# A change to a kernel

A Trainium2 kernel in Tile for eight cores. Each change is traced through the code before it is run; then its result is given, and at the end why.

## The inputs

From the reference program:

~~~python
D_MODEL = 1024
BATCH = 1
SEQ = 1024
DEPTH = 1
CHUNK = 64
Q_BLOCK = 128
SPARSE_Q_BLOCK = 64
D_MIX = D_MODEL
A_HEADS = 4
A_QK_DIM = 64
A_V_DIM = 2 * A_QK_DIM
A_WIDTH = A_HEADS * A_V_DIM
A_QK_WIDTH = A_HEADS * 2 * A_QK_DIM
B_HEADS = 8
B_HEAD_DIM = 64
B_WIDTH = B_HEADS * B_HEAD_DIM
IDX_HEADS = 4
IDX_DIM = 64
TOPK_MAX = 256
N_BUCKETS = 32
MAX_DISTANCE = 128
N_BIAS_HEADS = A_HEADS + B_HEADS
EPS = 1e-6
SPLIT_SIZES = (A_QK_WIDTH, A_QK_WIDTH, A_WIDTH, A_WIDTH,
               B_WIDTH, B_WIDTH, B_WIDTH, B_WIDTH,
               IDX_HEADS * IDX_DIM, IDX_DIM, IDX_HEADS)
D_IN_PROJ = sum(SPLIT_SIZES)
kernel_name = "hybrid_diffattn_dsa_streaming_block"
_drawn_inputs = setup_float32
def setup_float32(seed: int = 0) -> dict:
    key = jax.random.key(0)
    ks = jax.random.split(key, 12)
    f32 = jnp.float32
    x = jax.random.normal(ks[0], (BATCH, SEQ, D_MODEL), f32)
    norm_w = 1.0 + 0.01 * jax.random.normal(ks[1], (DEPTH, D_MODEL), f32)
    w_in = jax.random.normal(ks[2], (DEPTH, D_MODEL, D_IN_PROJ), f32) * D_MODEL ** -0.5
    w_out = jax.random.normal(ks[3], (DEPTH, D_MIX, D_MODEL), f32) * D_MIX ** -0.5
    lambda_q1 = 0.1 * jax.random.normal(ks[4], (DEPTH, A_QK_DIM), f32)
    lambda_k1 = 0.1 * jax.random.normal(ks[5], (DEPTH, A_QK_DIM), f32)
    lambda_q2 = 0.1 * jax.random.normal(ks[6], (DEPTH, A_QK_DIM), f32)
    lambda_k2 = 0.1 * jax.random.normal(ks[7], (DEPTH, A_QK_DIM), f32)
    subln_w = 1.0 + 0.01 * jax.random.normal(ks[8], (DEPTH, A_V_DIM), f32)
    rel_bias = 0.5 * jax.random.normal(ks[9], (N_BUCKETS, N_BIAS_HEADS), f32)
    final_norm_w = 1.0 + 0.01 * jax.random.normal(ks[10], (D_MODEL,), f32)
    return {"x": x, "norm_w": norm_w, "w_in": w_in, "w_out": w_out,
            "lambda_q1": lambda_q1, "lambda_k1": lambda_k1,
            "lambda_q2": lambda_q2, "lambda_k2": lambda_k2,
            "subln_w": subln_w, "rel_bias": rel_bias, "final_norm_w": final_norm_w}
def setup_float32(seed=0):
    import zlib
    import numpy as np
    out = dict(_drawn_inputs(seed))
    spreads = {}
    factors = {'norm_w': 6.452,
     'lambda_k1': 5.597,
     'lambda_q2': 5.953,
     'subln_w': 8.0,
     'final_norm_w': 5.843}
    for name, (base, spread) in spreads.items():
        noise = np.random.default_rng([zlib.crc32(name.encode()), seed]).standard_normal(out[name].shape)
        drawn = base * np.exp(spread * noise) if base else spread * noise
        out[name] = __import__('jax').numpy.asarray(drawn.astype(out[name].dtype))
    for name, factor in factors.items():
        out[name] = (out[name] * factor).astype(out[name].dtype)
    return out
def setup_inputs():
    return {k: jnp.asarray(v).astype(jnp.bfloat16) for k, v in setup_float32(0).items()}
~~~

## The kernel

This version passes the check below.

~~~python
from contextlib import ExitStack
import numpy as np
import ml_dtypes
import concourse.bass as bass
from concourse import mybir
from concourse.libnrt import PhysicalAddress
from concourse.replica_groups import get_dma_mask_from_physical, logical_to_physical_core_id
F32 = mybir.dt.float32
F16 = mybir.dt.float16
BF = mybir.dt.bfloat16
ACT = mybir.ActivationFunctionType
ALU = mybir.AluOpType
AX = mybir.AxisListType
GROUPS = [list(range(8))]
BUCKET_STEPS = [(-90, 14), (-63, 13), (-45, 12), (-31, 11), (-22, 10), (-15, 9), (-11, 8), (-7, 7), (-6, 6),
                (-5, 5), (-4, 4), (-3, 3), (-2, 2), (-1, 1), (0, 0), (1, 17), (2, 18), (3, 19), (4, 20), (5, 21),
                (6, 22), (7, 23), (8, 24), (12, 25), (16, 26), (23, 27), (32, 28), (46, 29), (64, 30), (91, 31)]
NEG = -60000.0
OFF = dict(aq=0, ak=512, av=1024, ag=1536, bq=2048, bk=2560, bv=3072, bg=3584, idx=4096)
ROUNDS = 7
SHR = 2.0 ** -40
TIE = 1e-30
def input_shard_spec():
    return {}
def _bucket_onehot():
    rel = np.arange(-255, 129)
    b = np.full(rel.shape, 15)
    for start, v in BUCKET_STEPS:
        b[rel >= start] = v
    e = np.zeros((32, rel.size), np.float32)
    e[b, np.arange(rel.size)] += 1.0
    e[15, :] -= 1.0
    return e.astype(ml_dtypes.bfloat16)
def _row_table():
    R = ROUNDS
    ulp = 2.0 ** -16
    steps = [65540]
    for _ in range(R):
        steps.append(-(-steps[-1] // 3))
    steps = steps[1:] + steps[-1:]
    tab = np.zeros((8, 128, 8 + 4 * R), np.float32)
    for c in range(8):
        for p in range(128):
            ext = c * 128 + 64 + (64 if p >= 64 else 0)
            if ext > 256:
                f = 256.0 / ext
                a, b = 1.01 * np.sqrt(f / (1 - f)), 1.01 * np.sqrt((1 - f) / f)
            else:
                a, b = 17.0, 0.5
            tab[c, p, 0:7] = (ext, -1.0 / ext, -(1 + 2e-6) / ext, 1.0 / (a + b), a / (a + b),
                              steps[0] * ulp + ulp / 4, 2 * steps[0] * ulp + ulp / 4)
    for r in range(R):
        tab[:, :, 8 + 4 * r:10 + 4 * r] = steps[r] * ulp
        for j in range(2):
            tab[:, :, 10 + 4 * r + j] = (j + 1) * (steps[r + 1] - steps[r]) * ulp
    return tab
def kernel(tc, ins, outs):
    nc = tc.nc
    V, S, G, T, D = nc.vector, nc.scalar, nc.gpsimd, nc.tensor, nc.sync
    x, w_in, w_out = ins["x"], ins["w_in"], ins["w_out"]
    out = outs[0]
    eye = np.eye(128, dtype=np.float32)
    c_idh = nc.inline_tensor(np.concatenate([eye, eye[::-1]], 1).astype(np.float16), "c_idh")
    c_oneh = nc.inline_tensor(_bucket_onehot(), "c_oneh")
    c_row = nc.inline_tensor(_row_table(), "c_row")
    c_iota = nc.inline_tensor(np.broadcast_to(np.arange(1024, dtype=np.float16), (128, 1024)).copy(), "c_iota")
    bias_dram = nc.dram_tensor("bias_scratch", [12, 384], F16)
    pid_s = nc.sync.partition_id()
    pid_t = nc.tensor.partition_id()
    wv = w_in[0].rearrange("(k p) e -> p k e", p=128)
    with tc.sbuf_pool(name="per", bufs=1) as per, tc.sbuf_pool(name="wk", bufs=2) as wk, \
            tc.sbuf_pool(name="sm", bufs=4) as sm:
        early = ExitStack()
        ps = early.enter_context(tc.psum_pool(name="ps", bufs=2))
        pt = early.enter_context(tc.psum_pool(name="pt", bufs=2))
        po = early.enter_context(tc.psum_pool(name="po", bufs=2))
        def P(shape, dt, name, tag=None):
            return per.tile(shape, dt, name=name, tag=tag or name)
        xown = P([128, 1024], BF, "xown")
        D.dma_start(out=xown[:], in_=x[0][bass.ds(pid_s * 128, 128), :])
        nwb = P([128, 1024], BF, "nwb", "g_nwb")
        D.dma_start(out=nwb[:], in_=ins["norm_w"][0].partition_broadcast(128))
        idhx = P([128, 256], F16, "idhx")
        D.dma_start(out=idhx[:], in_=c_idh[:, :])
        idh, exh = idhx[:, 0:128], idhx[:, 128:256]
        widx = P([128, 8, 324], BF, "widx", "g_widx")
        D.dma_start(out=widx[:, :, 256:324], in_=wv[:, :, 4352:4420])
        D.dma_start(out=widx[:, :, 0:256], in_=wv[:, :, 4096:4352])
        rowt = P([128, 8 + 4 * ROUNDS], F32, "rowt")
        D.dma_start(out=rowt[:], in_=c_row[bass.ds(pid_s, 1), :, :].rearrange("o p f -> (o p) f"))
        iota = P([128, 1024], F16, "iota")
        D.dma_start(out=iota[:], in_=c_iota[:, :])
        oneh = P([32, 384], BF, "oneh")
        D.dma_start(out=oneh[:], in_=c_oneh[:, :])
        relb = P([32, 12], BF, "relb")
        D.dma_start(out=relb[:], in_=ins["rel_bias"][:, :])
        wkq = P([128, 8, 256], BF, "wkq")
        for dst, off in ((0, OFF["bk"]), (64, OFF["ak"]), (128, OFF["bq"]), (192, OFF["aq"])):
            D.dma_start(out=wkq[:, :, dst:dst + 64], in_=wv[:, :, bass.ds(pid_s * 64 + off, 64)])
        mhalf = P([128, 8], F32, "mhalf")
        G.memset(mhalf[:], -0.5)
        kAll = P([128, 8, 1024], F16, "kAll", "g_kAll")
        qAll = P([128, 8, 128], F16, "qAll")
        QB = P([128, 4, 128], F16, "QB")
        V.memset(kAll[64:128], 0.0)
        V.memset(qAll[64:128], 0.0)
        V.memset(QB[64:128], 0.0)
        pb = po.tile([128, 512], F32, name="o")
        T.matmul(pb[0:12, 0:384], lhsT=relb[:], rhs=oneh[:], start=True, stop=True)
        bsb = P([12, 384], F16, "bsb")
        S.copy(out=bsb[:], in_=pb[0:12, 0:384])
        D.dma_start(out=bias_dram[:, :], in_=bsb[:])
        junk = wk.tile([128, 1024], BF, name="junk")
        r_ = P([128, 1], F32, "r_")
        S.activation(out=junk[:], in_=xown[:], func=ACT.Square, accum_out=r_[:])
        V.tensor_scalar(out=r_[:], in0=r_[:], scalar1=1.0 / 1024, scalar2=1e-6, op0=ALU.mult, op1=ALU.add)
        G.tensor_tensor(out=r_[:], in0=r_[:], in1=mhalf[:, 0:1], op=ALU.pow)
        h32 = P([128, 1024], F32, "h32", "g_h32")
        hhi = P([128, 1024], F16, "hhi", "g_hhi")
        hlo = P([128, 1024], F16, "hlo", "g_hlo")
        hT = P([128, 8, 128], F16, "hT")
        lT = P([128, 8, 128], F16, "lT", "g_lT")
        tph = pt.tile([128, 8, 128], F16, name="tp", tag="t")
        tpl = pt.tile([128, 8, 128], F16, name="tp", tag="t")
        for n in range(2):
            sl = slice(n * 512, (n + 1) * 512)
            V.scalar_tensor_tensor(out=h32[:, sl], in0=xown[:, sl], scalar=r_[:], in1=nwb[:, sl], op0=ALU.mult, op1=ALU.mult)
            S.copy(out=hhi[:, sl], in_=h32[:, sl])
            for k in range(n * 4, n * 4 + 4):
                T.transpose(tph[:, k, :], hhi[:, k * 128:(k + 1) * 128], idh)
            V.tensor_tensor(out=hlo[:, sl], in0=h32[:, sl], in1=hhi[:, sl], op=ALU.subtract)
            V.tensor_copy(out=hT[:, n * 4:n * 4 + 4, :], in_=tph[:, n * 4:n * 4 + 4, :])
            for k in range(n * 4, n * 4 + 4):
                T.transpose(tpl[:, k, :], hlo[:, k * 128:(k + 1) * 128], idh)
            S.copy(out=lT[:, n * 4:n * 4 + 4, :], in_=tpl[:, n * 4:n * 4 + 4, :])
        kp = po.tile([128, 512], F32, name="o")
        for g, src in enumerate((hT, lT)):
            for k in range(8):
                T.matmul(kp[:, 0:68], lhsT=src[:, k, :], rhs=widx[:, k, 256:324], start=(g == 0 and k == 0), stop=(g == 1 and k == 7))
        khl = P([128, 128], F16, "khl")
        iw = P([128, 4], F32, "iw")
        S.copy(out=khl[:, 0:64], in_=kp[:, 0:64])
        V.tensor_tensor(out=khl[:, 64:128], in0=kp[:, 0:64], in1=khl[:, 0:64], op=ALU.subtract)
        V.tensor_copy(out=iw[:], in_=kp[:, 64:68])
        tpk = pt.tile([128, 8, 128], F16, name="tp", tag="t")
        T.transpose(tpk[:, 0, :], khl[:], idh)
        kidx = P([128, 128], F16, "kidx")
        V.tensor_copy(out=kidx[:], in_=tpk[:, 0, :])
        KA3 = P([128, 8, 128], F16, "KA")
        KA = KA3[:].rearrange("p r f -> p (r f)")
        hA, hB = P([128, 8, 512], F16, "hA"), P([128, 8, 512], F16, "hB")
        with tc.collective(replica_groups=GROUPS, shared_outs=[KA3[:], hA[:], hB[:]], sems=3) as cc:
            ra, rb, rc = cc.sems
            ib = cc.remote_dma_broadcast_einops(hA[:], hT[:, 0:4, :].rearrange("p k q -> p (k q)"), remote_sem=rb, repeat="R p f -> S p R f")
            ia = cc.remote_dma_broadcast_einops(KA3[:], kidx[:], remote_sem=ra, repeat="R p f -> S p R f")
            ic = cc.remote_dma_broadcast_einops(hB[:], hT[:, 4:8, :].rearrange("p k q -> p (k q)"), remote_sem=rc, repeat="R p f -> S p R f")
            cc.wait_inc(rb, ib, acquire=[hA[:]])
            cc.wait_inc(ra, ia, acquire=[KA3[:]])
            cc.wait_inc(rc, ic, acquire=[hB[:]])
        hv = [t_[:].rearrange("p r (k q) -> p r k q", k=4) for t_ in (hA, hB)]
        wo = P([128, 8, 1024], BF, "wo")
        wvg = P([128, 8, 320], BF, "wvg")
        G.tensor_copy(out=wvg[:, 0, 0:1], in_=hB[:, 0, 0:1])
        for dst, n, off in ((0, 128, (pid_s // 2) * 128 + OFF["av"]), (128, 64, pid_s * 64 + OFF["bv"]),
                            (192, 64, pid_s * 64 + OFF["ag"]), (256, 64, pid_s * 64 + OFF["bg"])):
            D.dma_start(out=wvg[:, :, dst:dst + n], in_=wv[:, :, bass.ds(off, n)])
        hank = P([128, 256], F16, "hank")
        src = bias_dram[bass.ds(pid_s // 2, 1), :]
        D.dma_start(out=hank[:], in_=bass.AP(src.tensor, src.offset, [[1, 128], [1, 256]]))
        G.memset(hank[64:128, 192:256], NEG)
        bd = bias_dram[:, :]
        hankB = P([128, 8, 256], F16, "hankB")
        D.dma_start(out=hankB[:], in_=bass.AP(bd.tensor, 4 * 384, [[1, 128], [384, 8], [1, 256]]))
        lamt = P([128, 4, 64], BF, "lamt")
        subw = P([128, 128], BF, "subw")
        fnw = P([128, 1024], BF, "fnw")
        G.tensor_copy(out=subw[:, 0:1], in_=hB[:, 0, 0:1])
        G.tensor_copy(out=fnw[:, 0:1], in_=hB[:, 0, 0:1])
        G.tensor_copy(out=wo[:, 0, 0:1], in_=hB[:, 0, 0:1])
        D.dma_start(out=subw[:], in_=ins["subln_w"][0].partition_broadcast(128))
        D.dma_start(out=wo[:], in_=w_out[0].rearrange("(k p) e -> p k e", p=128))
        D.dma_start(out=fnw[:], in_=ins["final_norm_w"][:].partition_broadcast(128))
        qp = po.tile([128, 512], F32, name="o")
        for g, src in enumerate((hT, lT)):
            for k in range(8):
                T.matmul(qp[:, 0:256], lhsT=src[:, k, :], rhs=widx[:, k, 0:256], start=(g == 0 and k == 0), stop=(g == 1 and k == 7))
        qd = P([128, 4, 128], F16, "qd")
        ql = P([128, 4, 64], F16, "ql")
        q3 = qp[:, 0:256].rearrange("p (h d) -> p h d", h=4)
        S.copy(out=qd[:, :, 0:64], in_=q3)
        S.copy(out=qd[:, :, 64:128], in_=q3)
        V.tensor_tensor(out=ql[:], in0=q3, in1=qd[:, :, 0:64], op=ALU.subtract)
        tpq = pt.tile([128, 8, 128], F16, name="tp", tag="t")
        for h in range(4):
            T.transpose(tpq[:, h, :], qd[:, h, :], idh)
            T.transpose(tpq[0:64, 4 + h, :], ql[:, h, :], idh)
        QA = P([128, 4, 128], F16, "QA")
        V.tensor_copy(out=QA[:], in_=tpq[:, 0:4, :])
        S.copy(out=QB[0:64], in_=tpq[0:64, 4:8, :])
        ext = P([128, 1], F32, "ext")
        V.scalar_tensor_tensor(out=ext[:], in0=khl[:, 0:1], scalar=0.0, in1=rowt[:, 0:1], op0=ALU.mult, op1=ALU.add)
        pen = P([128, 1024], F32, "pen")
        V.tensor_scalar(out=pen[:], in0=iota[:], scalar1=ext[:], scalar2=-1e30, op0=ALU.is_ge, op1=ALU.mult)
        alw = P([128, 1024], BF, "alw")
        V.tensor_scalar(out=alw[:], in0=iota[:], scalar1=ext[:], scalar2=None, op0=ALU.is_lt)
        kk = P([128, 3], F32, "kk")
        G.memset(kk[:, 0:1], 768.0)
        G.memset(kk[:, 1:2], 512.0)
        G.memset(kk[:, 2:3], 768.0)
        E_ = mybir.EngineType
        main = ExitStack()
        main.enter_context(tc.manual_schedule(engines={E_.PE, E_.DVE, E_.Activation}))
        sc = P([128, 1024], F32, "sc", "g_sc")
        eq = P([128, 1024], F16, "eq", "g_hhi")
        s1, s2 = P([128, 2], F32, "s1"), P([128, 2], F32, "s2")
        qT, kT = P([128, 1024], F16, "qT"), P([128, 1024], F16, "kT")
        lps, pks = [], []
        def score_mm(g):
            n, h = g // 4, g % 4
            sl = slice(n * 512, (n + 1) * 512)
            lp = po.tile([128, 512], F32, name="o") if h % 2 else pt.tile([128, 512], F32, name="tp", tag="t")
            T.matmul(lp[:], lhsT=QA[:, h, :], rhs=KA[:, sl], start=True, stop=False)
            T.matmul(lp[:], lhsT=QB[:, h, :], rhs=KA[:, sl], start=False, stop=True)
            lps.append(lp)
        def score_acc(g):
            n, h = g // 4, g % 4
            sl = slice(n * 512, (n + 1) * 512)
            rl = wk.tile([128, 512], F32, name="rl", bufs=3)
            S.activation(out=rl[:], in_=lps[g][:], func=ACT.Relu)
            V.scalar_tensor_tensor(out=sc[:, sl], in0=rl[:], scalar=iw[:, h:h + 1], in1=(sc if h else pen)[:, sl], op0=ALU.mult, op1=ALU.add)
        def score_stats(n):
            sl = slice(n * 512, (n + 1) * 512)
            scm = wk.tile([128, 512], F32, name="rl", bufs=3)
            V.scalar_tensor_tensor(out=scm[:], in0=sc[:, sl], scalar=1.0, in1=alw[:, sl], op0=ALU.mult, op1=ALU.mult, accum_out=s1[:, n:n + 1])
            junk = wk.tile([128, 1024], BF, name="junk")
            S.activation(out=junk[:, 0:512], in_=scm[:], func=ACT.Square, accum_out=s2[:, n:n + 1])
            (V if n else G).tensor_scalar(out=eq[:, sl], in0=sc[:, sl], scalar1=0.0, scalar2=None, op0=ALU.is_equal)
        def kq_mm(i):
            if i % 16 == 0:
                pks.append(ps.tile([128, 1024], F32, name="s"))
            n, k, c0 = i % 16 // 8, i % 8, i // 16 * 128
            T.matmul(pks[-1][:, n * 512:(n + 1) * 512], lhsT=wkq[:, k, c0:c0 + 128], rhs=hv[k // 4][:, n * 4:n * 4 + 4, k % 4, :], start=(k == 0), stop=(k == 7))
        for g in range(8):
            score_mm(g)
            if g >= 3:
                kq_mm(2 * (g - 3))
                kq_mm(2 * (g - 3) + 1)
            score_acc(g)
            if g % 4 == 3:
                score_stats(g // 4)
        for i in range(10, 32):
            kq_mm(i)
        S.copy(out=kT[:], in_=pks[0][:])
        with tc.collective(replica_groups=GROUPS, shared_outs=[kAll[0:64]], sems=1) as cc:
            (ra,) = cc.sems
            ia = cc.remote_dma_broadcast_einops(kAll[0:64], kT[0:64, :], remote_sem=ra, repeat="R p f -> S p R f")
            cc.wait_inc(ra, ia, acquire=[kAll[0:64]])
        mu, ve, isd, off = (P([128, 1], F32, n_) for n_ in ("mu", "ve", "isd", "off"))
        cj = P([128, 1024], F16, "cj")
        zr = P([128, 1024], F16, "zr", "g_hlo")
        low = P([128, 1024], F32, "low", "g_h32")
        scp = P([128, 1024], F32, "scp")
        u = P([128, 1024], F16, "u")
        cc2, bb, tp_, tq = (P([128, 2], F32, n_) for n_ in ("cc2", "bb", "tp_", "tq"))
        nb = P([128, 1], F32, "nb")
        def scan(q):
            sl = slice(q * 256, (q + 1) * 256)
            V.tensor_tensor_scan(out=zr[:, sl], data0=eq[:, sl], data1=eq[:, sl], initial=zr[:, q * 256 - 1:q * 256] if q else 0.0,
                                 op0=ALU.add, op1=ALU.bypass)
        V.tensor_scalar(out=mu[:], in0=s1[:, 0:1], scalar1=s1[:, 1:2], scalar2=rowt[:, 1:2], op0=ALU.add, op1=ALU.mult)
        V.tensor_scalar(out=ve[:], in0=s2[:, 0:1], scalar1=s2[:, 1:2], scalar2=rowt[:, 2:3], op0=ALU.add, op1=ALU.mult)
        V.scalar_tensor_tensor(out=ve[:], in0=mu[:], scalar=mu[:], in1=ve[:], op0=ALU.mult, op1=ALU.add)
        V.tensor_scalar(out=ve[:], in0=ve[:], scalar1=-1.0, scalar2=1e-30, op0=ALU.mult, op1=ALU.max)
        G.tensor_tensor(out=isd[:], in0=ve[:], in1=mhalf[:, 0:1], op=ALU.pow)
        G.tensor_scalar(out=scp[:], in0=sc[:], scalar1=SHR, scalar2=0.0, op0=ALU.mult, op1=ALU.add)
        scan(0)
        V.tensor_scalar(out=isd[:], in0=isd[:], scalar1=rowt[:, 3:4], scalar2=None, op0=ALU.mult)
        V.scalar_tensor_tensor(out=off[:], in0=mu[:], scalar=isd[:], in1=rowt[:, 4:5], op0=ALU.mult, op1=ALU.add)
        scan(1)
        S.activation(out=u[:], in_=sc[:], func=ACT.Relu, scale=isd[:], bias=off[:])
        S.activation(out=qT[:], in_=pks[1][:], func=ACT.Copy, scale=0.125)
        with tc.collective(replica_groups=GROUPS, shared_outs=[qAll[0:64]], sems=1) as cc:
            (rb,) = cc.sems
            ib = cc.remote_dma_broadcast_einops(qAll[0:64], qT[0:64, :].rearrange("p (s f) -> p s f", s=8), remote_sem=rb, rearrange="R p S f -> S p R f")
            cc.wait_inc(rb, ib, acquire=[qAll[0:64]])
        early.close()
        late = ExitStack()
        ps = late.enter_context(tc.psum_pool(name="ps2", bufs=3))
        pt = late.enter_context(tc.psum_pool(name="pt2", bufs=2))
        tcs = [rowt[:, 5:7]]
        def probe(r, on_act):
            a = tcs[-1]
            V.tensor_scalar(out=cj[:], in0=u[:], scalar1=a[:, 0:1], scalar2=None, op0=ALU.is_lt, op1=ALU.add, accum_out=cc2[:, 0:1])
            if on_act:
                jk = wk.tile([128, 1024], BF, name="junk")
                S.activation(out=jk[:], in_=u[:], func=ACT.Sign, bias=a[:, 1:2], scale=-1.0, accum_out=cc2[:, 1:2])
            else:
                V.tensor_scalar(out=cj[:], in0=u[:], scalar1=a[:, 1:2], scalar2=None, op0=ALU.is_lt, op1=ALU.add, accum_out=cc2[:, 1:2])
            V.tensor_tensor(out=tp_[:], in0=a, in1=rowt[:, 10 + 4 * r:12 + 4 * r], op=ALU.add)
        def step(r, on_act):
            V.scalar_tensor_tensor(out=bb[:], in0=cc2[:], scalar=1.0, in1=kk[:, 0:2] if on_act else kk[:, 0:3:2], op0=ALU.mult, op1=ALU.is_le, accum_out=nb[:])
            V.scalar_tensor_tensor(out=tq[:], in0=rowt[:, 8 + 4 * r:10 + 4 * r], scalar=nb[:], in1=tp_[:], op0=ALU.mult, op1=ALU.add)
            tcs.append(tq[:])
        chi, need, nd, ex, thr = (P([128, 1], F32, n_) for n_ in ("chi", "need", "nd", "ex", "thr"))
        m8, sel8 = P([128, 8], F32, "m8"), P([128, 8], F32, "sel8")
        msk = P([128, 1024], BF, "msk")
        def tie_break():
            G.tensor_scalar(out=low[:], in0=zr[:], scalar1=-TIE, scalar2=0.0, op0=ALU.mult, op1=ALU.add)
            G.tensor_tensor(out=scp[:], in0=scp[:], in1=low[:], op=ALU.add)
        def last_keys():
            jk = wk.tile([128, 1024], BF, name="junk")
            S.activation(out=jk[:], in_=u[:], func=ACT.Sign, bias=tq[:, 0:1], scale=-1.0, accum_out=chi[:])
            V.scalar_tensor_tensor(out=low[:], in0=u[:], scalar=tq[:, 0:1], in1=scp[:], op0=ALU.is_ge, op1=ALU.subtract, reverse1=True)
            V.max(out=m8[:], in_=low[:])
            V.tensor_scalar(out=need[:], in0=chi[:], scalar1=0.5, scalar2=-257.0, op0=ALU.mult, op1=ALU.add)
            V.tensor_scalar(out=nd[:], in0=need[:], scalar1=7.0, scalar2=0.0, op0=ALU.min, op1=ALU.max)
            V.tensor_tensor(out=ex[:], in0=nd[:], in1=need[:], op=ALU.subtract)
            V.scalar_tensor_tensor(out=sel8[:], in0=iota[:, 0:8], scalar=nd[:], in1=m8[:], op0=ALU.is_equal, op1=ALU.mult, accum_out=thr[:])
            V.tensor_scalar(out=ex[:], in0=ex[:], scalar1=TIE, scalar2=None, op0=ALU.mult)
            V.tensor_scalar(out=thr[:], in0=thr[:], scalar1=ex[:], scalar2=-1e17, op0=ALU.add, op1=ALU.max)
            for n in range(2):
                sl = slice(n * 512, (n + 1) * 512)
                V.tensor_scalar(out=msk[:, sl], in0=scp[:, sl], scalar1=thr[:], scalar2=NEG, op0=ALU.is_lt, op1=ALU.mult)
        vv = P([128, 8, 128], F16, "vv")
        vB = P([128, 8, 64], F16, "vB")
        sendA = P([128, 8, 256], F16, "sendA")
        pvs, ths = [None] * 4, [None] * 4
        def v_mm(w):
            pvs[w] = ps.tile([128, 1024], F32, name="s")
            for i in range(2):
                for k in range(8):
                    T.matmul(pvs[w][:, i * 512:i * 512 + 320], lhsT=hv[k // 4][:, 2 * w + i, k % 4, :], rhs=wvg[:, k, :], start=(k == 0), stop=(k == 7))
        def v_out(w):
            p3 = pvs[w][:].rearrange("p (a f) -> p a f", a=2)
            tt = slice(2 * w, 2 * w + 2)
            ths[w] = sm.tile([128, 2, 128], F16, name="th")
            S.copy(out=vv[:, tt, :], in_=p3[:, :, 0:128])
            S.copy(out=vB[:, tt, :], in_=p3[:, :, 128:192])
            S.activation(out=ths[w][:], in_=p3[:, :, 192:320], func=ACT.Tanh, scale=0.5)
        def v_gate(w):
            p3 = pvs[w][:].rearrange("p (a f) -> p a f", a=2)
            V.scalar_tensor_tensor(out=sendA[:, 2 * w:2 * w + 2, 128:256], in0=ths[w][:], scalar=1.0, in1=p3[:, :, 192:320], op0=ALU.add, op1=ALU.mult)
        asp, anm, asu, apr, atp, apT, aop = ([None] * 8 for _ in range(7))
        def a_s(i):
            w = (i + 1) * 128
            sp = asp[i] = ps.tile([128, 1024], F32, name="s")
            b0 = max(0, (i - 1) * 128)
            for c0 in range(0, w, 512):
                c1 = min(w, c0 + 512)
                a0, a1 = max(b0, c0), min(w, c1)
                T.matmul(sp[:, c0:c1], lhsT=qT[64:128, i * 128:(i + 1) * 128], rhs=kT[64:128, c0:c1], start=True, stop=a1 <= a0)
                if a1 > a0:
                    h0 = a0 - (i - 1) * 128
                    T.matmul(sp[:, a0:a1], lhsT=exh, rhs=hank[:, h0:h0 + a1 - a0], start=False, stop=True)
        def a_n(i):
            anm[i] = sm.tile([128, 1], F32, name="nm")
            V.tensor_reduce(out=anm[i][:], in_=asp[i][:, 0:(i + 1) * 128], axis=AX.X, op=ALU.max, negate=True)
        def a_e(i):
            apr[i] = wk.tile([128, 1024], F16, name="pr")
            asu[i] = sm.tile([128, 1], F32, name="su")
            S.activation(out=apr[i][:, 0:(i + 1) * 128], in_=asp[i][:, 0:(i + 1) * 128], func=ACT.Exp, bias=anm[i][:], accum_out=asu[i][:])
        def a_t(i):
            atp[i] = pt.tile([128, 8, 128], F16, name="tp", tag="t")
            for j in range(i + 1):
                T.transpose(atp[i][:, j, :], apr[i][:, j * 128:(j + 1) * 128], idh)
        def a_c(i):
            apT[i] = wk.tile([128, 8, 128], F16, name="pT")
            S.copy(out=apT[i][:, 0:i + 1, :], in_=atp[i][:, 0:i + 1, :])
        def a_v(i):
            aop[i] = pt.tile([128, 512], F32, name="op", tag="t")
            for j in range(i + 1):
                T.matmul(aop[i][:, 0:128], lhsT=apT[i][:, j, :], rhs=vv[:, j, :], start=(j == 0), stop=(j == i))
        def a_o(i):
            rs = sm.tile([128, 1], F32, name="rs")
            V.reciprocal(out=rs[:], in_=asu[i][:])
            V.tensor_scalar(out=sendA[:, i, 0:128], in0=aop[i][:, 0:128], scalar1=rs[:], scalar2=None, op0=ALU.mult)
        vAll = P([128, 8, 512], F16, "vAll")
        lpr, lsum, lexp, nlam = P([128, 2, 64], F32, "lpr"), P([128, 2], F32, "lsum"), P([128, 2], F32, "lexp"), P([128, 1], F32, "nlam")
        v_mm(0)
        a_s(0)
        a_s(1)
        probe(0, True)
        scan(2)
        step(0, True)
        v_out(0)
        v_mm(1)
        probe(1, True)
        scan(3)
        tie_break()
        step(1, True)
        a_n(0)
        a_n(1)
        a_e(0)
        a_e(1)
        a_t(0)
        a_s(2)
        probe(2, True)
        v_gate(0)
        step(2, True)
        v_out(1)
        a_c(0)
        a_t(1)
        a_v(0)
        a_s(3)
        v_mm(2)
        probe(3, True)
        a_n(2)
        step(3, True)
        a_c(1)
        a_e(2)
        a_o(0)
        a_v(1)
        a_t(2)
        probe(4, False)
        a_n(3)
        a_o(1)
        v_gate(1)
        step(4, False)
        a_c(2)
        a_e(3)
        v_out(2)
        a_v(2)
        a_t(3)
        a_s(4)
        v_mm(3)
        probe(5, False)
        v_gate(2)
        a_n(4)
        step(5, False)
        a_c(3)
        a_e(4)
        v_out(3)
        a_v(3)
        a_t(4)
        a_s(5)
        with tc.collective(replica_groups=GROUPS, shared_outs=[vAll[:]], sems=1) as cc:
            (ra,) = cc.sems
            ia = cc.remote_dma_broadcast_einops(vAll[:], vB[:].rearrange("p t f -> p (t f)"), remote_sem=ra, repeat="R p f -> S p R f")
            cc.wait_inc(ra, ia, acquire=[vAll[:]])
        probe(6, False)
        a_o(2)
        a_n(5)
        step(6, False)
        a_s(6)
        a_c(4)
        a_e(5)
        a_v(4)
        a_t(5)
        v_gate(3)
        a_o(3)
        last_keys()
        G.tensor_copy(out=lamt[:, :, 0:1], in_=tq[:, 0:1].unsqueeze(2).to_broadcast([128, 4, 1]))
        for i, nme in enumerate(("lambda_q1", "lambda_k1", "lambda_q2", "lambda_k2")):
            D.dma_start(out=lamt[:, i, :], in_=ins[nme][0].partition_broadcast(128))
        G.tensor_tensor(out=lpr[:], in0=lamt[:, 0::2, :], in1=lamt[:, 1::2, :], op=ALU.mult)
        sw = P([128, 128], F32, "sw")
        G.tensor_scalar(out=sw[:], in0=subw[:], scalar1=0.4, scalar2=0.0, op0=ALU.mult, op1=ALU.add)
        a_n(6)
        a_e(6)
        a_c(5)
        a_v(5)
        a_s(7)
        a_o(4)
        a_n(7)
        a_e(7)
        a_t(6)
        a_c(6)
        a_v(6)
        a_o(5)
        a_t(7)
        a_c(7)
        a_v(7)
        V.tensor_reduce(out=lsum[:], in_=lpr[:], axis=AX.X, op=ALU.add)
        S.activation(out=lexp[:], in_=lsum[:], func=ACT.Exp)
        V.tensor_scalar(out=nlam[:], in0=lexp[:, 1:2], scalar1=lexp[:, 0:1], scalar2=-0.2, op0=ALU.subtract, op1=ALU.add)
        mixA, mixB = P([128, 4, 128], F16, "mixA"), P([128, 8, 64], F16, "mixB")
        mT = P([128, 8, 128], F16, "mT")
        ad, asq = P([128, 4, 128], F32, "ad", "g_lT"), P([128, 4, 128], F32, "asq", "g_nwb")
        ams, gs = P([128, 4], F32, "ams"), P([128, 4, 128], F32, "gs", "g_hhi")
        sps, nms, sus, rss, prs, tps, pTs, ops = ([None] * 8 for _ in range(8))
        yps = []
        def b_scores(h):
            sp = sps[h] = ps.tile([128, 1024], F32, name="s")
            for n in range(2):
                T.matmul(sp[:, n * 512:(n + 1) * 512], lhsT=qAll[:, h, :], rhs=kAll[:, h, n * 512:(n + 1) * 512], start=True, stop=False)
            for w_ in range(2):
                T.matmul(sp[:, bass.ds(((pid_t + 7 + w_) % 8) * 128, 128)], lhsT=exh, rhs=hankB[:, h, w_ * 128:(w_ + 1) * 128], start=False, stop=False)
        def b_mask(h):
            for n in range(2):
                T.matmul(sps[h][:, n * 512:(n + 1) * 512], lhsT=idh, rhs=msk[:, n * 512:(n + 1) * 512], start=False, stop=True)
        def b_max(h):
            nms[h] = sm.tile([128, 1], F32, name="nm")
            V.tensor_reduce(out=nms[h][:], in_=sps[h][:], axis=AX.X, op=ALU.max, negate=True)
        def b_exp(h):
            prs[h] = wk.tile([128, 1024], F16, name="pr")
            sus[h] = sm.tile([128, 1], F32, name="su")
            S.activation(out=prs[h][:], in_=sps[h][:], func=ACT.Exp, bias=nms[h][:], accum_out=sus[h][:])
        def b_transpose(h):
            tps[h] = pt.tile([128, 8, 128], F16, name="tp", tag="t")
            for j in range(8):
                T.transpose(tps[h][:, j, :], prs[h][:, j * 128:(j + 1) * 128], idh)
        def b_copy(h):
            pTs[h] = wk.tile([128, 8, 128], F16, name="pT")
            (V.tensor_copy if h in (2, 5, 6, 7) else S.copy)(out=pTs[h][:], in_=tps[h][:])
        def b_values(h):
            ops[h] = pt.tile([128, 512], F32, name="op", tag="t")
            for j in range(8):
                T.matmul(ops[h][:, 0:64], lhsT=pTs[h][:, j, :], rhs=vAll[:, h, j * 64:(j + 1) * 64], start=(j == 0), stop=(j == 7))
        def b_out(h):
            rs = sm.tile([128, 1], F32, name="rs")
            V.reciprocal(out=rs[:], in_=sus[h][:])
            if h < 4:
                V.tensor_scalar(out=mixB[:, h, :], in0=ops[h][:, 0:64], scalar1=rs[:], scalar2=None, op0=ALU.mult)
            else:
                V.scalar_tensor_tensor(out=mixB[:, h, :], in0=ops[h][:, 0:64], scalar=rs[:], in1=recvA[:, h, 192:256], op0=ALU.mult, op1=ALU.mult)
        def project(n, k):
            for k_ in k:
                T.matmul(yps[0][:, n * 512:(n + 1) * 512], lhsT=mT[:, k_, :], rhs=wo[:, k_, n * 512:(n + 1) * 512], start=False, stop=(k_ == 7))
        def turn(src, k0, n):
            t_ = ps.tile([128, 8, 128], F16, name="s")
            for j in range(n):
                T.transpose(t_[:, j, :], src[:, j * 128:(j + 1) * 128], idh)
            return t_
        def turned(t_, k0, n, scale):
            S.activation(out=mT[:, k0:k0 + n, :], in_=t_[:, 0:n, :], func=ACT.Copy, scale=scale)
        mixBf = mixB[:].rearrange("p a b -> p (a b)")
        mixAf = mixA[:].rearrange("p a b -> p (a b)")
        def combine(step):
            if step == 1:
                V.tensor_reduce(out=ams[:], in_=asq[:], axis=AX.X, op=ALU.add)
                V.tensor_scalar(out=ams[:], in0=ams[:], scalar1=1.0 / 128, scalar2=1e-6, op0=ALU.mult, op1=ALU.add)
                G.tensor_tensor(out=ams[:], in0=ams[:], in1=mhalf[:, 0:4], op=ALU.pow)
                G.tensor_tensor(out=gs[:], in0=gs[:], in1=ad[:], op=ALU.mult)
            if step == 3:
                V.tensor_tensor(out=mixA[:], in0=gs[:], in1=ams[:].unsqueeze(2).to_broadcast([128, 4, 128]), op=ALU.mult)
        yss = P([128, 2], F32, "yss")
        z = P([128, 1024], F32, "z", "g_sc")
        yo = P([128, 1024], BF, "yo", "g_hlo")
        ynr = P([128, 1], F32, "ynr")
        for h in range(3):
            b_scores(h)
        a_o(6)
        a_o(7)
        recvA = P([128, 8, 256], F16, "recvA", "g_widx")
        with tc.collective(replica_groups=GROUPS, shared_outs=[recvA[:]], sems=1) as cc:
            (ra,) = cc.sems
            ia = cc.remote_dma_broadcast_einops(recvA[:], sendA[:], remote_sem=ra, rearrange="R p S f -> S p R f")
            cc.wait_inc(ra, ia, acquire=[recvA[:]])
        G.tensor_scalar(out=ad[:], in0=recvA[:, 1::2, 0:128], scalar1=nlam[:], scalar2=0.0, op0=ALU.mult, op1=ALU.add)
        G.tensor_tensor(out=ad[:], in0=ad[:], in1=recvA[:, 0::2, 0:128], op=ALU.add)
        G.tensor_tensor(out=asq[:], in0=ad[:], in1=ad[:], op=ALU.mult)
        for a in range(4):
            G.tensor_tensor(out=gs[:, a, :].rearrange("p (a b) -> p a b", a=2), in0=recvA[:, 2 * a:2 * a + 2, 128:192],
                            in1=sw[:].rearrange("p (a b) -> p a b", a=2), op=ALU.mult)
        for h in range(3):
            b_mask(h)
            b_max(h)
            if h < 2:
                b_exp(h)
        b_transpose(0)
        for h in range(8):
            b_copy(h)
            if h + 2 < 8:
                b_exp(h + 2)
            if h + 3 < 8:
                b_scores(h + 3)
                b_mask(h + 3)
                b_max(h + 3)
            if h == 5:
                yps.append(ps.tile([128, 1024], F32, name="s"))
                for n in range(2):
                    T.matmul(yps[0][:, n * 512:(n + 1) * 512], lhsT=idh, rhs=xown[:, n * 512:(n + 1) * 512], start=True, stop=False)
            if h in (6, 7):
                project(h - 6, range(0, 4))
            if h == 7:
                project(0, range(4, 6))
            b_values(h)
            b_out(h)
            if h + 1 < 8:
                b_transpose(h + 1)
            combine(h)
            if h == 4:
                V.tensor_tensor(out=mixB[:, 0:4, :], in0=mixB[:, 0:4, :], in1=recvA[:, 0:4, 192:256], op=ALU.mult)
            if h == 5:
                tA = turn(mixAf, 0, 4)
                turned(tA, 0, 4, 1.0)
            if h == 6:
                tB = turn(mixBf, 4, 2)
                turned(tB, 4, 2, 0.5)
        project(1, range(4, 6))
        tB = turn(mixBf[:, 256:512], 6, 2)
        turned(tB, 6, 2, 0.5)
        for n in range(2):
            project(n, range(6, 8))
        yp = yps[0]
        for n in range(2):
            sl = slice(n * 512, (n + 1) * 512)
            junk = wk.tile([128, 1024], BF, name="junk")
            S.activation(out=junk[:, 0:512], in_=yp[:, sl], func=ACT.Square, accum_out=yss[:, n:n + 1])
            V.tensor_tensor(out=z[:, sl], in0=yp[:, sl], in1=fnw[:, sl], op=ALU.mult)
        V.tensor_scalar(out=ynr[:], in0=yss[:, 0:1], scalar1=yss[:, 1:2], scalar2=1.0 / 1024, op0=ALU.add, op1=ALU.mult)
        V.tensor_scalar(out=ynr[:], in0=ynr[:], scalar1=1e-6, scalar2=None, op0=ALU.add)
        G.tensor_tensor(out=ynr[:], in0=ynr[:], in1=mhalf[:, 0:1], op=ALU.pow)
        S.activation(out=yo[:, 512:1024], in_=z[:, 512:1024], func=ACT.Copy, scale=ynr[:])
        V.tensor_scalar(out=yo[:, 0:512], in0=z[:, 0:512], scalar1=ynr[:], scalar2=None, op0=ALU.mult)
        main.close()
        late.close()
        fin = P([128, 8, 1024], BF, "fin", "g_kAll")
        with tc.collective(replica_groups=GROUPS, shared_outs=[fin[:]], sems=2) as cc:
            ra, rb = cc.sems
            for arm in tc.SwitchCoreId([mybir.EngineType.Pool, mybir.EngineType.SP]):
                rank = arm.logical % 8
                node = arm.pa.node_id
                cores = [logical_to_physical_core_id(arm.logical - rank + r, node) for r in range(8)]
                masks = [get_dma_mask_from_physical(cores[r], cores[0]) for r in range(8)]
                near = [r for r in range(1, 8) if masks[r].bit_count() == 16]
                far = [r for r in range(1, 8) if r not in near]
                if rank:
                    root = PhysicalAddress.from_phys(cores[0], node_id=node)
                    cc.remote_dma(fin[:, rank, :], yo[:], remote_sem=ra if rank in near else rb, pid=root.pnc, routing_id=root.rid, dma_engine_mask=masks[rank])
                    continue
                cc.wait_entry_barrier(synchronizes=[fin[:]])
                D.dma_start(out=out[0, 0:128, :], in_=yo[:])
                for sem, ranks in ((ra, near), (rb, far)):
                    if ranks:
                        cc.wait_inc(sem, sum(masks[r].bit_count() for r in ranks), acquire=[fin[:, r, :] for r in ranks])
                    for r in ranks:
                        D.dma_start(out=out[0, r * 128:(r + 1) * 128, :], in_=fin[:, r, :])
~~~

## The check

Each version is built for the chip and then run in the instruction-level simulator with its race detector on. The run must end, and the outputs must be finite and agree with the reference within bounds. A version can fail by a data race, a semaphore race, a deadlock, NaN or inf, wrong values, a read of memory that it has not written, or a refusal by the build. The simulator fills memory that was never written with NaN and refuses most reads of bytes that still belong to an earlier tile. Tile gives a tile its slot at its first write; tiles of one tag take their slots in the order in which the code first writes them, while other ready work may be reordered; a deadlock over slots is found when the kernel is built.

## Change 1, to the kernel above

~~~diff
--- before.py
+++ after.py
@@ -70,10 +70,9 @@
     wv = w_in[0].rearrange("(k p) e -> p k e", p=128)
     with tc.sbuf_pool(name="per", bufs=1) as per, tc.sbuf_pool(name="wk", bufs=2) as wk, \
             tc.sbuf_pool(name="sm", bufs=4) as sm:
-        early = ExitStack()
-        ps = early.enter_context(tc.psum_pool(name="ps", bufs=2))
-        pt = early.enter_context(tc.psum_pool(name="pt", bufs=2))
-        po = early.enter_context(tc.psum_pool(name="po", bufs=2))
+        late = ExitStack()
+        ps = late.enter_context(tc.psum_pool(name="ps", bufs=3))
+        pt = late.enter_context(tc.psum_pool(name="pt", bufs=2))
         def P(shape, dt, name, tag=None):
             return per.tile(shape, dt, name=name, tag=tag or name)
         xown = P([128, 1024], BF, "xown")
@@ -102,10 +101,9 @@
         kAll = P([128, 8, 1024], F16, "kAll", "g_kAll")
         qAll = P([128, 8, 128], F16, "qAll")
         QB = P([128, 4, 128], F16, "QB")
-        V.memset(kAll[64:128], 0.0)
         V.memset(qAll[64:128], 0.0)
         V.memset(QB[64:128], 0.0)
-        pb = po.tile([128, 512], F32, name="o")
+        pb = ps.tile([128, 512], F32, name="s")
         T.matmul(pb[0:12, 0:384], lhsT=relb[:], rhs=oneh[:], start=True, stop=True)
         bsb = P([12, 384], F16, "bsb")
         S.copy(out=bsb[:], in_=pb[0:12, 0:384])
@@ -115,6 +113,8 @@
         S.activation(out=junk[:], in_=xown[:], func=ACT.Square, accum_out=r_[:])
         V.tensor_scalar(out=r_[:], in0=r_[:], scalar1=1.0 / 1024, scalar2=1e-6, op0=ALU.mult, op1=ALU.add)
         G.tensor_tensor(out=r_[:], in0=r_[:], in1=mhalf[:, 0:1], op=ALU.pow)
+        for j in range(8):
+            G.memset(kAll[64:128, j, :], 0.0)
         h32 = P([128, 1024], F32, "h32", "g_h32")
         hhi = P([128, 1024], F16, "hhi", "g_hhi")
         hlo = P([128, 1024], F16, "hlo", "g_hlo")
@@ -133,7 +133,7 @@
             for k in range(n * 4, n * 4 + 4):
                 T.transpose(tpl[:, k, :], hlo[:, k * 128:(k + 1) * 128], idh)
             S.copy(out=lT[:, n * 4:n * 4 + 4, :], in_=tpl[:, n * 4:n * 4 + 4, :])
-        kp = po.tile([128, 512], F32, name="o")
+        kp = ps.tile([128, 512], F32, name="s")
         for g, src in enumerate((hT, lT)):
             for k in range(8):
                 T.matmul(kp[:, 0:68], lhsT=src[:, k, :], rhs=widx[:, k, 256:324], start=(g == 0 and k == 0), stop=(g == 1 and k == 7))
@@ -170,6 +170,7 @@
         G.memset(hank[64:128, 192:256], NEG)
         bd = bias_dram[:, :]
         hankB = P([128, 8, 256], F16, "hankB")
+        G.tensor_copy(out=hankB[:, 0, 0:1], in_=hB[:, 0, 0:1])
         D.dma_start(out=hankB[:], in_=bass.AP(bd.tensor, 4 * 384, [[1, 128], [384, 8], [1, 256]]))
         lamt = P([128, 4, 64], BF, "lamt")
         subw = P([128, 128], BF, "subw")
@@ -180,7 +181,7 @@
         D.dma_start(out=subw[:], in_=ins["subln_w"][0].partition_broadcast(128))
         D.dma_start(out=wo[:], in_=w_out[0].rearrange("(k p) e -> p k e", p=128))
         D.dma_start(out=fnw[:], in_=ins["final_norm_w"][:].partition_broadcast(128))
-        qp = po.tile([128, 512], F32, name="o")
+        qp = ps.tile([128, 512], F32, name="s")
         for g, src in enumerate((hT, lT)):
             for k in range(8):
                 T.matmul(qp[:, 0:256], lhsT=src[:, k, :], rhs=widx[:, k, 0:256], start=(g == 0 and k == 0), stop=(g == 1 and k == 7))
@@ -218,7 +219,7 @@
         def score_mm(g):
             n, h = g // 4, g % 4
             sl = slice(n * 512, (n + 1) * 512)
-            lp = po.tile([128, 512], F32, name="o") if h % 2 else pt.tile([128, 512], F32, name="tp", tag="t")
+            lp = ps.tile([128, 512], F32, name="s") if g in (1, 3, 5) else pt.tile([128, 512], F32, name="tp", tag="t")
             T.matmul(lp[:], lhsT=QA[:, h, :], rhs=KA[:, sl], start=True, stop=False)
             T.matmul(lp[:], lhsT=QB[:, h, :], rhs=KA[:, sl], start=False, stop=True)
             lps.append(lp)
@@ -283,10 +284,6 @@
             (rb,) = cc.sems
             ib = cc.remote_dma_broadcast_einops(qAll[0:64], qT[0:64, :].rearrange("p (s f) -> p s f", s=8), remote_sem=rb, rearrange="R p S f -> S p R f")
             cc.wait_inc(rb, ib, acquire=[qAll[0:64]])
-        early.close()
-        late = ExitStack()
-        ps = late.enter_context(tc.psum_pool(name="ps2", bufs=3))
-        pt = late.enter_context(tc.psum_pool(name="pt2", bufs=2))
         tcs = [rowt[:, 5:7]]
         def probe(r, on_act):
             a = tcs[-1]
@@ -377,77 +374,83 @@
         vAll = P([128, 8, 512], F16, "vAll")
         lpr, lsum, lexp, nlam = P([128, 2, 64], F32, "lpr"), P([128, 2], F32, "lsum"), P([128, 2], F32, "lexp"), P([128, 1], F32, "nlam")
         v_mm(0)
-        a_s(0)
-        a_s(1)
         probe(0, True)
         scan(2)
         step(0, True)
-        v_out(0)
+        a_s(0)
+        a_s(1)
         v_mm(1)
         probe(1, True)
         scan(3)
         tie_break()
         step(1, True)
+        v_out(0)
+        probe(2, True)
         a_n(0)
         a_n(1)
+        step(2, True)
         a_e(0)
         a_e(1)
         a_t(0)
+        a_t(1)
         a_s(2)
-        probe(2, True)
-        v_gate(0)
-        step(2, True)
+        a_s(3)
         v_out(1)
-        a_c(0)
-        a_t(1)
-        a_v(0)
-        a_s(3)
         v_mm(2)
         probe(3, True)
+        v_gate(0)
+        step(3, True)
+        a_c(0)
+        a_c(1)
+        a_v(0)
+        a_v(1)
         a_n(2)
-        step(3, True)
-        a_c(1)
+        a_n(3)
         a_e(2)
-        a_o(0)
-        a_v(1)
+        a_e(3)
         a_t(2)
-        probe(4, False)
-        a_n(3)
-        a_o(1)
-        v_gate(1)
-        step(4, False)
-        a_c(2)
-        a_e(3)
-        v_out(2)
-        a_v(2)
         a_t(3)
         a_s(4)
         v_mm(3)
+        a_o(0)
+        a_o(1)
+        probe(4, False)
+        v_gate(1)
+        step(4, False)
+        v_out(2)
+        a_c(2)
+        a_c(3)
+        a_v(2)
+        a_v(3)
+        a_s(5)
         probe(5, False)
+        a_n(4)
         v_gate(2)
-        a_n(4)
         step(5, False)
-        a_c(3)
         a_e(4)
         v_out(3)
-        a_v(3)
-        a_t(4)
-        a_s(5)
         with tc.collective(replica_groups=GROUPS, shared_outs=[vAll[:]], sems=1) as cc:
             (ra,) = cc.sems
             ia = cc.remote_dma_broadcast_einops(vAll[:], vB[:].rearrange("p t f -> p (t f)"), remote_sem=ra, repeat="R p f -> S p R f")
             cc.wait_inc(ra, ia, acquire=[vAll[:]])
+        a_n(5)
+        a_e(5)
+        a_t(4)
+        a_s(6)
+        a_t(5)
+        a_s(7)
+        a_c(4)
+        a_c(5)
+        a_v(4)
+        a_v(5)
         probe(6, False)
+        a_n(6)
         a_o(2)
-        a_n(5)
+        a_o(3)
         step(6, False)
-        a_s(6)
-        a_c(4)
-        a_e(5)
-        a_v(4)
-        a_t(5)
         v_gate(3)
-        a_o(3)
+        a_e(6)
+        a_t(6)
         last_keys()
         G.tensor_copy(out=lamt[:, :, 0:1], in_=tq[:, 0:1].unsqueeze(2).to_broadcast([128, 4, 1]))
         for i, nme in enumerate(("lambda_q1", "lambda_k1", "lambda_q2", "lambda_k2")):
@@ -455,18 +458,12 @@
         G.tensor_tensor(out=lpr[:], in0=lamt[:, 0::2, :], in1=lamt[:, 1::2, :], op=ALU.mult)
         sw = P([128, 128], F32, "sw")
         G.tensor_scalar(out=sw[:], in0=subw[:], scalar1=0.4, scalar2=0.0, op0=ALU.mult, op1=ALU.add)
-        a_n(6)
-        a_e(6)
-        a_c(5)
-        a_v(5)
-        a_s(7)
-        a_o(4)
         a_n(7)
         a_e(7)
-        a_t(6)
         a_c(6)
+        a_o(4)
+        a_o(5)
         a_v(6)
-        a_o(5)
         a_t(7)
         a_c(7)
         a_v(7)
~~~

### Trace

1. The diff, hunk by hunk.
 - Pools: `early` with ps (2), pt (2) and po (2) goes; `late` opens at the top with ps `bufs=3` and pt `bufs=2`.
 - `V.memset(kAll[64:128], 0.0)` becomes eight `G.memset(kAll[64:128, j, :], 0.0)` after the pow on `r_`.
 - `pb`, `kp` and `qp` move from po tag "o" to ps tag "s".
 - A `G.tensor_copy` from `hB` into `hankB[:, 0, 0:1]` is added before the hankB DMA.
 - `score_mm` takes ps for g in (1, 3, 5), else pt tag "t".
 - The mid-kernel close of `early` and opening of ps2/pt2 goes.
 - The calls from `v_mm(0)` to `a_v(7)` are reordered: `a_s`, `a_n`, `a_e`, `a_t`, `a_c`, `a_v`, `a_o`, `v_mm`, `v_out`, `v_gate`, `probe`.

2. PSUM space. A [128,1024] F32 tile is 4 KiB per partition, two banks. Three "s" slots take six banks and two "t" slots take two (a [128,8,128] F16 tile is 2 KiB). That makes eight of eight banks. `pb`, `kp` and `qp` are 2 KiB tiles inside a 4 KiB slot. Space fits.

3. kAll zeros. Does anyone else write partitions 64 to 127 before they are read? The broadcast targets `kAll[0:64]` only, and j = 0..7 covers all eight planes. The Pool engine writes SBUF, which is legal, and `b_scores` reads kAll much later under the same tile, so Tile's tracking orders it. `fin` reuses "g_kAll" as before. Closed.

4. hankB. The Pool copy writes one F16 column, and the DMA then overwrites the whole tile. It is a write after a write on one tile, which Tile orders. The source `hB` is acquired by `cc.wait_inc(rc, ic, acquire=[hB[:]])`. Closed.

5. Score phase, "s" slots. The order of first writes is pb, kp, qp, lp1, lp3, pks0, lp5, pks1. At g = 3, pks0 is first written while lp3 is live; lp1 went with `score_acc(1)`. At g = 5, lp5 finds lp1's slot free. At i = 16, pks1 finds lp3's slot, freed by `score_acc(3)`. On "t" the order is lp0, lp2, lp4, lp6, lp7; lp7 needs lp4 freed, and `score_acc(4)` precedes it. No cycle.

6. The new order runs under `tc.manual_schedule(engines={E_.PE, E_.DVE, E_.Activation})`, so PE, DVE and ACT each follow the code's order. Start of "s": pvs0 takes lp5's slot, asp0 takes pks0's (kT copy) and asp1 takes pks1's (qT activation). `v_mm(1)` then finds three live tiles: pvs0, asp0, asp1. Can one go without PE? ACT runs the signs, `v_out(0)`, `a_e(0)`; DVE runs `probe(2)`, `a_n(0)`. None of these needs `v_mm(1)`, so asp0 is freed after `a_e(0)`. Closed.

7. Next trip. `a_s(2)` takes asp1's slot after `a_e(1)`. `a_s(3)` finds pvs0, pvs1, asp2 live; `v_gate(0)` on DVE follows `probe(3)` and needs only `v_out(0)`, so pvs0 goes. `v_mm(2)` finds pvs1, asp2, asp3 live. `v_gate(1)` stands behind `a_o(0)`, which needs `a_v(0)`, later on PE: does that lock? asp2 offers another way: DVE `a_n(2)` and ACT `a_c(0)`, `a_c(1)`, `a_e(2)` need only `a_t(0)`, `a_t(1)` and `a_s(2)`, all earlier on PE. `pr` has two slots and apr0 is done after `a_t(0)`. It opens.

8. "t" slots there. atp0 and atp1 hold both. `a_v(0)` takes atp0's after `a_c(0)`, and `a_v(1)` takes atp1's after `a_c(1)`. `a_t(2)` then needs aop0 freed. DVE reads `a_n(2)`, `a_n(3)`, `a_o(0)`, `a_o(1)`, and both scores are already issued, so aop0 and aop1 go and atp2 and atp3 get slots.

9. Middle trip, "s". `a_s(4)` takes asp3's slot after `a_e(3)`. `v_mm(3)` finds pvs1, pvs2, asp4 live; DVE reaches `v_gate(1)` after `a_o(1)` and `probe(4)`, so it opens. PE then runs `a_v(2)` and `a_v(3)`: aop2 needs atp2 released by `a_c(2)`, aop3 needs atp3 released by `a_c(3)`. ACT reads `v_out(2)`, `a_c(2)`, `a_c(3)`, none waiting on later PE work. Both "t" slots now hold aop2 and aop3. `a_s(5)` takes pvs2's slot after `v_gate(2)`.

10. The next PE call is `a_t(4)`: `atp[i] = pt.tile([128, 8, 128], F16, name="tp", tag="t")`. It needs a "t" slot, and the holders are aop2 and aop3, from `aop[i] = pt.tile([128, 512], F32, name="op", tag="t")`. Who reads those last? `a_o`: `V.tensor_scalar(out=sendA[:, i, 0:128], in0=aop[i][:, 0:128], ...)`. Where do `a_o(2)` and `a_o(3)` stand on DVE? From `step(5, False)` the DVE order is `a_n(5)`, `probe(6, False)`, `a_n(6)`, `a_o(2)`, `a_o(3)`.

11. Can `a_n(6)` pass? It reads `asp[i][:, 0:(i + 1) * 128]`, so it needs `a_s(6)`. PE order is `a_s(5)`, `a_t(4)`, `a_s(6)`, `a_t(5)`, `a_s(7)`. So `a_t(4)` waits for `a_o(2)` or `a_o(3)`; both stand behind `a_n(6)` on DVE; `a_n(6)` waits for `a_s(6)`; `a_s(6)` stands behind `a_t(4)` on PE. The ring closes.

12. Is there another slot or exit? The "t" tag has exactly two slots, po no longer exists, and atp2 and atp3 are already spent, since aop2 and aop3 took their places. Tiles of one tag are first written in code order, and aop2 and aop3 come before atp4. PE and DVE are both in the manual set, so `a_o(2)` cannot overtake `a_n(6)`, nor `a_s(6)` overtake `a_t(4)`. The Trainium skill's TensorE page states that the engine pulls only LDWEIGHTS ahead while MATMULs stay in program order, which gives no escape. In the old order `a_o(2)` came straight after `probe(6)`, before `a_n(5)`, and `a_o(3)` came without needing a blocked PE score. The ring is new and does not depend on timing.

13. Remaining places. `last_keys` stays after `step(6)`, and `recvA` and the B part are unchanged. `G.memset(hank...)` is untouched. No operand is newly illegal.

14. Weighing. No space refusal and no unordered access turned up; the ring over the two "t" slots at `a_t(4)` holds on every schedule and would be found while the slots are given out at build. The forecast is a deadlock.

Verdict before the run: it deadlocks (chance of passing: 3 in 100).

### Result

The version deadlocked.

~~~text
concourse.bass_interp.DeadlockException: Deadlock detected!
Tile tp_670 (needed by I-671, InstMatmult from kernel.py::362) is waiting for a slot of tag 't' of pool 'pt' (bufs=2); all of that tag's slots are held by op_633, op_637.
If the tiles on a line above must be live at the same time, raise bufs= for their tag or give some of them another tag.
Core 0, ins I-672, InstMatmult from kernel.py::362 deadlocked waiting for instruction I-671, InstMatmult from kernel.py::362 to start in instruction I-672
Core 0, ins I-673, InstMatmult from kernel.py::362 deadlocked waiting for instruction I-672, InstMatmult from kernel.py::362 to start in instruction I-673
Core 0, ins I-675, InstMatmult from kernel.py::362 deadlocked waiting for instruction I-673, InstMatmult from kernels/tile_own_f
~~~

## Trying a fix

Steps 10 to 12 found this ring. `tp_670` is atp4, first written by I-671 in `a_t(4)`; `op_633` and `op_637` are aop2 and aop3, filling `bufs=2`. Their readers must precede the moved `a_n(6)` on DVE. Exchanging those calls keeps the paired PE order.

~~~diff
--- before.py
+++ after.py
@@ -445,7 +445,7 @@
         a_v(5)
         probe(6, False)
-        a_n(6)
         a_o(2)
         a_o(3)
+        a_n(6)
         step(6, False)
         v_gate(3)
~~~

`a_o(2)` and `a_o(3)` now need only finished PE work, so atp4 and atp5 get slots and `a_s(6)` can issue before `a_n(6)`. At `a_t(6)`, `a_n(7)` stands before `a_o(4)`, but `a_s(7)` is already issued. The three "s" slots and four "su" slots also recount without a ring. No space is added. A race hidden behind the deadlock is the remaining risk. Chance of passing: 87 in 100.

The patched version passed the check.

The run confirms that exchanging `a_n(6)` with `a_o(2)` and `a_o(3)` cures the ring for the check and that it hid no second fault. The patched version was not run on a chip. The try's "must precede" is too strong: `a_t(4)` needs one slot, so `a_o(2)` alone ahead of `a_n(6)`, or `a_s(6)` ahead of `a_t(4)` on PE, would also break the ring. It gives up only `a_n(6)` going ahead of these outputs.

## Why change 1 failed

The rule that decides: when every slot of its tag is held, a tile's first write waits until one holder is released, so at least one release must not stand, on its own engine, behind an instruction that needs work queued after that write. It comes from the two slots of tag 't' and the code order that `manual_schedule` keeps. Before the change, `a_o(2)` followed `probe(6, False)`, ahead of `a_n(5)`, and `a_t(4)` needed only that.

On a chip. The build stops while the instructions are being ordered, so no program exists and nothing reaches a chip.

The trace in hindsight. Steps 10 to 12 decided the case and hold. Steps 6 to 9, which closed the earlier slot trips, agree with the tile at which the build stopped. The trace named no second fault, and the run of the patched version shows none: the pool merge, the Pool memsets of `kAll`, the `hankB` seed and the score slots of steps 2 to 5 stayed as the change left them.

To carry over. When calls are reordered under `manual_schedule`, list for each tile tag who reads the current holders last, and check that for at least one holder neither that reader nor any earlier instruction on its engine needs, directly or through another engine, the next tile's first write or work queued behind it.
